# A change to a kernel

A Trainium2 kernel in raw Bass. Each change is traced through the code before it is run; then its result is given, and at the end why.

## The inputs

From the reference program:

~~~python
D_MODEL = 1024
BATCH = 1
SEQ = 128
DEPTH = 2
DEC_BATCH = 1
DEC_SEQ = 256
PAST_LEN = 128
GRID_W = 64
N_MIX = (DEPTH + 1) // 2
N_CONV = DEPTH // 2
MLA_HEADS = 8
MLA_NOPE = 64
MLA_ROPE = 32
MLA_V = 64
Q_LORA = 384
KV_LORA = 256
ROPE_BASE = 10000.0
Q_BLOCK = 128
RET_HEADS = 8
RET_DK = 64
RET_DV = 64
RET_CHUNK = 128
EVEN_SPLITS = (Q_LORA, KV_LORA, MLA_ROPE, RET_HEADS * RET_DK, RET_HEADS * RET_DK,
               RET_HEADS * RET_DV, RET_HEADS * RET_DV)
IN_EVEN = sum(EVEN_SPLITS)
MIX_WIDTH = MLA_HEADS * MLA_V + RET_HEADS * RET_DV
CONV_W = 3
D_FF = 2816
N_EXPERTS = 8
TOP_K = 2
D_FF_EXPERT = 2816
ALPHA = (2.0 * DEPTH) ** 0.25
BETA = (8.0 * DEPTH) ** -0.25
kernel_name = 'hybrid_mla_retention_shortconv_diffusion_step'
~~~

The reference program's inputs, by name, type and shape:

~~~text
x_prompt: float32 [1, 128, 1024]
x_sample: float32 [1, 256, 1024]
c: float32 [1, 1024]
cache_ckv: float32 [1, 1, 128, 256]
cache_kpe: float32 [1, 1, 128, 32]
state_ret_fwd: float32 [1, 1, 8, 64, 64]
state_ret_bwd: float32 [1, 1, 8, 64, 64]
c_ctx: float32 [1024]
w_mod: float32 [2, 1024, 6144]
b_mod: float32 [2, 6144]
ln_g: float32 [2, 2, 1024]
ln_b: float32 [2, 2, 1024]
w_in_mix: float32 [1, 1024, 2720]
q_a_gain: float32 [1, 384]
kv_a_gain: float32 [1, 256]
w_q_b: float32 [1, 384, 768]
w_kv_b: float32 [1, 256, 1024]
ret_decay_fwd: float32 [1, 8]
ret_decay_bwd: float32 [1, 8]
w_out_mix: float32 [1, 1024, 1024]
w_in_conv: float32 [1, 1024, 3072]
conv_w: float32 [1, 3, 1024]
w_out_conv: float32 [1, 1024, 1024]
ffn_gate: float32 [1, 1024, 2816]
ffn_up: float32 [1, 1024, 2816]
ffn_down: float32 [1, 2816, 1024]
router_w: float32 [1, 1024, 8]
router_b: float32 [1, 8]
exp_gate: float32 [1, 8, 1024, 2816]
exp_up: float32 [1, 8, 1024, 2816]
exp_down: float32 [1, 8, 2816, 1024]
~~~

## The kernel

This version passes the check below. Parts that the changes do not touch are left out, as marked.

~~~python
from contextlib import ExitStack
import numpy as np
import concourse.bass as bass
from concourse import mybir
from concourse.bass import ds
F32 = mybir.dt.float32
F32R = mybir.dt.float32r
I32 = mybir.dt.int32
ALU = mybir.AluOpType
ACT = mybir.ActivationFunctionType
AX = mybir.AxisListType.X
P = 128
D = 1024
KD = D // P
TILES = 3
T_ALL = TILES * P
PAST = 128
Q_LORA, KV_LORA, ROPE, NOPE, HEADS, DV = 384, 256, 32, 64, 8, 64
HD = HEADS * DV
KQ, KKV = Q_LORA // P, KV_LORA // P
IN_EVEN = Q_LORA + KV_LORA + ROPE + 4 * HD
FF = 2816
# ... lines 23 to 28 left out
C_Q, C_KV, C_PE = 0, Q_LORA, Q_LORA + KV_LORA
C_RQ = C_PE + ROPE
C_RK, C_RV, C_RG = C_RQ + HD, C_RQ + 2 * HD, C_RQ + 3 * HD
PROJ_CHUNKS = [(0, C_RQ // 2), (C_RQ // 2, C_RQ // 2), (C_RQ, 512), (C_RK, 512), (C_RV, 512), (C_RG, 512)]
RET_CHUNKS = range(2, 6)
UNIT = 2048
RAW = 3
SPLIT = 3
AHEAD = 2
PAIR = 256
PAIRS = FF // PAIR
PHASE_PAIRS = [range(0, 6), range(6, PAIRS)]
PHASE_DOWN = [[2] * len(p) for p in PHASE_PAIRS]
WIDE = 2 * PAIR
CHUNK_PAIRS = [(0, 1), (2, 3), (4, 5), (6, 7), (8, 9), (10,)]
PHASE_CHUNKS = [range(0, 3), range(3, 6)]
CHUNKS = len(CHUNK_PAIRS)
FFN_UNITS = 3 * PAIRS
GATHER_AT = FFN_UNITS - 5
MOD_CHUNKS = [(layer, v, h) for layer in (0, 1) for v in range(6) for h in (0, 1)]
MOD_FIRST = [0, 1, 2, 3]
MOD_IN_PROJ = [6, 7]
MOD_AFTER_PROJ = [8, 9]
# ... lines 52 to 62 stand in the diff
GATE_PLACE = [MOD_ORDER.index(g) for g in (4, 10, 16, 22)]
def _stream():
    out, at = [], {}
    def add(name, n, key=None):
        at[name if key is None else (name, key)] = len(out)
        out.extend((name, key, i) for i in range(n))
    def mods(chunks):
        for g in chunks:
            add("mod", 2, g)
# ... lines 72 to 78 left out
    mods(MOD_AFTER_MLA)
    for c in RET_CHUNKS:
        for h in (0, 1):
# ... lines 82 to 88 stand in the diff
        add("ffn", 1, u)
    mods([MOD_LN1])
    for n in range(12):
# ... lines 92 to 97 left out
STREAM, AT = _stream()
U_MOE = len(STREAM)
U_KV, U_QA, U_QB, U_OUT0, U_OUT1 = (AT[x] for x in ("kv", "qa", "qb", "out0", "out1"))
assert FFN_UNITS % RAW == 0 and FFN_UNITS % SPLIT == 0
def dense_unit(u):
    return AT["ffn", u]
# ... lines 104 to 138 left out
    at, cols = 0, {}
    for k, v in parts.items():
        cols[k] = (at, at + v.shape[1])
# ... lines 142 to 146 left out
def weight_unit(w, n, expert=None):
    def halves(mat, c0, width, k0, nk):
        half = (nk + 1) // 2
        src = mat.rearrange("(k p) n -> p k n", p=P)
        return [(b - a, src[:, k0 + a:k0 + b, c0:c0 + width]) for a, b in ((0, half), (half, nk))]
    def rows(mat, k0):
        src = mat.rearrange("(k p) n -> p k n", p=P)
        return [(1, src[:, k0 + a:k0 + a + 1, :]) for a in (0, 1)]
    def ffn(gate, up, down, i):
        for phase in (0, 1):
            pairs, downs = PHASE_PAIRS[phase], PHASE_DOWN[phase]
            if i < 2 * len(pairs):
                chunk = CHUNK_PAIRS[PHASE_CHUNKS[phase][i // 4]]
                c, k0 = chunk[0] * PAIR, 4 * (i % 2)
                if len(chunk) == 2:
                    return halves((gate, up)[i % 4 // 2], c, WIDE, k0, 4)
                return [(4, m.rearrange("(k p) n -> p k n", p=P)[:, k0:k0 + 4, c:c + PAIR]) for m in (gate, up)]
            i -= 2 * len(pairs)
            if i < len(downs):
                return rows(down, 2 * pairs[0] + 2 * i)
            i -= len(downs)
# ... lines 168 to 171 left out
        layer, v, half = MOD_CHUNKS[key]
# ... lines 173 to 188 left out
    name, key, _ = STREAM[n] if n < U_MOE else ("moe", None, 0)
    first, words = {"qa": (2 * HD, KQ * HD), "qb": (2 * HEADS * ROPE, KQ * HEADS * ROPE)}.get(name, (UNIT // 2, UNIT))
    if name == "proj":
        first, words = (c * PROJ_CHUNKS[key[0]][1] for c in (2, 4))
    return slice(0, first), slice(first, words)
def build(nc, t, outs):
    ctx = ExitStack()
    with ctx:
        sems = {}
        def sem(name):
            if name not in sems:
                sems[name] = ctx.enter_context(nc.semaphore(name))
            return sems[name]
        KB = 1024
# ... lines 203 to 205 left out
        ctx.enter_context(nc.sbuf_tensor("arena", [P, (arena_bytes - 64) // 4], F32))
        at = [base + 64]
# ... lines 208 to 220 left out
        R_X = region(12 * KB)
        X = place("X", [P, TILES, D], F32, R_X)
        R_H, R_G, R_P, R_Y = region(24 * KB), region(24 * KB), region(36 * KB), region(12 * KB)
# ... lines 224 to 244 left out
        hT = [place(f"hT_{x}", [P, KD, T_ALL], F32R, R_H, o * KB) for x, o in (("hi", 0), ("lo", 12))]
        tile_bytes, ret_cols = 4 * IN_EVEN, 4 * C_RQ
        ckvT = [place(f"ckvT_{x}", [P, KKV, 4 * P], F32R, R_P, ret_cols + o * KB) for x, o in (("hi", 0), ("lo", 4))]
        qnT = [place(f"qnT_{x}", [P, KQ, T_ALL], F32R, R_P, ret_cols + o * tile_bytes) for x, o in (("hi", 1), ("lo", 2))]
# ... lines 249 to 257 left out
        ln_rows = place("ln_rows", [P, 2, D], F32, R_G, 0)
# ... lines 259 to 283 left out
        m4_mid = [place(f"m4_mid_{x}", [P, 512], F32R, R_P, o * tile_bytes) for x, o in (("hi", 2), ("lo", 1))]
        gate_bias_mid = place("gate_bias_mid", [P, D], F32, R_P, 32640)
        prodT = [place(f"prodT_{x}", [P, 12, T_ALL], F32R, R_P, o * KB) for x, o in (("hi", 0), ("lo", 18))]
        byT = [place(f"byT_{x}", [P, KD, T_ALL], F32R, R_P, o * KB) for x, o in (("hi", 0), ("lo", 12))]
# ... lines 288 to 294 left out
        mixT = [place(f"mixT_{x}", [P, KD, T_ALL], F32R, R_H, o * KB) for x, o in (("hi", 0), ("lo", 12))]
# ... lines 296 to 323 left out
        ps = ctx.enter_context(nc.psum_tensor("ps", [P, 8, 512], F32))
        block = ctx.enter_context(nc.Block())
        def val(k, per, e):
            return k if e is None else e * per + k
        def act_split(act, n, e=None):
            s = n % SPLIT
            if n >= SPLIT:
                act.wait_ge(sem("w_used"), val(n - SPLIT + 1, FFN_UNITS, e))
            for part, cols in enumerate(unit_parts(n)):
                act.wait_ge(sem(f"raw_landed{n % RAW}_{part}"), val(16 * (n // RAW + 1), 16 * FFN_UNITS // RAW, e))
                nc.scalar.copy(w_hi[:, s, cols], raw[:, n % RAW, cols]).then_inc(sem("w_hi_ready"), 1)
        def dve_split(dve, n, e=None):
            s = n % SPLIT
            for part, cols in enumerate(unit_parts(n)):
                dve.wait_ge(sem("w_hi_ready"), val(2 * n + part + 1, 2 * FFN_UNITS, e))
                nc.vector.tensor_tensor(w_lo[:, s, cols], raw[:, n % RAW, cols], w_hi[:, s, cols].bitcast(F32),
# ... lines 340 to 347 stand in the diff
        class Routed:
            def __init__(self, eng, kind, name):
                self.eng, self.kind, self.name = eng, kind, name
                self.counts = [eng.alloc_register(f"{name}_count{e}") for e in range(N_EXP)]
                self.behind = [eng.alloc_register(f"{name}_{what}") for what in ("tiles", "scatters")]
# ... lines 353 to 359 left out
            def add(self, tiles):
                self.eng.reg_add(self.behind[0], self.behind[0], tiles)
                self.eng.reg_add(self.behind[1], self.behind[1], (1, 4, 6)[tiles - 1])
            def by_tiles(self, e, expert):
                eng, name = self.eng, self.name
                count, (tiles0, scat0) = self.counts[e], self.so_far()
                eng.br_lt(count, P + 1, on_true=f"{name}_one{e}", on_false=f"{name}_more{e}")
                with nc.body(f"{name}_one{e}", valid_engines=[self.kind]):
                    past = eng.mark_branch_hint_location()
                    expert(1, e, tiles0, scat0)
# ... lines 370 to 381 stand in the diff
        def split_in_loop(eng, one, u, e):
            if u + AHEAD < FFN_UNITS:
                if u:
                    one(eng, U_MOE + u + AHEAD, e)
            elif e < N_EXP - 1:
                one(eng, U_MOE + u + AHEAD, e)
        class Weights:
            def __init__(self, pe, n, e=None):
                pe.wait_ge(sem("w_ready"), val(2 * n + 2, 2 * FFN_UNITS, e))
                self.hi, self.lo = w_hi[:, n % SPLIT, :], w_lo[:, n % SPLIT, :]
            def used(self, ins):
                ins.then_inc(sem("w_used"), 1)
        def product3(out, a, b, start, stop):
            nc.tensor.matmul(out, a[0], b[0], start=start, stop=False)
            nc.tensor.matmul(out, a[0], b[1], start=False, stop=False)
            return nc.tensor.matmul(out, a[1], b[0], start=False, stop=stop)
# ... lines 398 to 401 left out
        def mod_sums(g):
            if g in MOD_MID:
                return proj[:, 2, 0:HD]
            return m4_last[MOD_LAST.index(g)][:, :] if g in MOD_LAST else m4[:, :]
        def gate_parts(g):
            return [x[:, :] for x in (m4_mid if g in MOD_MID else m4_parts)]
        ckv_dst, kpe_dst = outs[2], outs[3]
        @block.sync
        def _(sp):
            def load(n, e=None):
                for (nk, src), (part, cols) in zip(weight_unit(t, n, e), enumerate(unit_parts(n))):
# ... lines 413 to 415 left out
                    dst = raw[:, n % RAW, cols].rearrange("p (k n) -> p k n", k=nk)
# ... lines 417 to 445 left out
        def _(pool):
            step = [0]
            def chain(ins):
                step[0] += 1
                ins.then_inc(sem("pool_step"), 1)
                pool.wait_ge(sem("pool_step"), step[0])
            def get(dst, src, name):
                pool.dma_start(dst, src).then_inc(sem(name), 16)
            pool.wait_ge(sem("w_used"), 3)
            get(X[:, 0, :], t["x_prompt"][0], "x_in")
            get(X[:, 1:3, :], t["x_sample"][0].rearrange("(t p) d -> p t d", p=P), "x_in")
            pool.wait_ge(sem("w_used"), 2 * len(MOD_FIRST))
# ... lines 458 to 495 left out
            for k in range(4):
# ... lines 497 to 502 left out
                    pool.wait_ge(sem("x_full"), TILES * k)
# ... lines 504 to 507 left out
                if k < 2:
                    nl, nv = ((0, 5), (1, 2))[k]
                    pool.wait_ge(sem("post_done"), MOD_POSTS[GATE_PLACE[k] + 2])
                    get(gate_bias[:, :], t["b_mod"][nl][nv * D:(nv + 1) * D].unsqueeze(0).broadcast_to([P, D]), "gbias_in")
                for i in range(TILES):
                    if k == 3 and i == 2:
                        pool.wait_ge(sem("x_ready"), TILES * k + 1)
                        pool.wait_ge(sem("ln_rows_in"), 32 * (k + 1))
                        chain(pool.tensor_tensor(X[:, 0, :], X[:, 0, :], last_rows[:, 0, :], ALU.mult))
                        pool.tensor_tensor(X[:, 0, :], X[:, 0, :], last_rows[:, 1, :], ALU.add).then_inc(sem("y_ready0"), 1)
                    pool.wait_ge(sem("ln_var"), TILES * k + i + 1)
                    pool.tensor_tensor(mv[:, i, 3:4], mv[:, i, 2:3], cst("mhalf")[:, 0:1], ALU.pow).then_inc(sem("ln_pow"), 1)
# ... lines 520 to 543 stand in the diff
                        mm(ps[:, 6, :], st_cond[:, kc, :], w.hi[:, cols], start=kc == 0, stop=False)
                        last = mm(ps[:, 6, :], st_cond[:, kc, :], w.lo[:, cols], start=False, stop=kc == KD - 1)
                    w.used(last)
            def mod_post(g, conds=(0, 1)):
                place_ = MOD_ORDER.index(g)
                pe.wait_ge(sem("m4_ready"), place_ + 1)
                posts = MOD_POSTS[place_]
                if posts >= 1:
                    pe.wait_ge(sem("post_done"), posts)
                if g in GATES:
                    pe.wait_ge(sem("selrow_ready"), 1)
                    pe.wait_ge(sem("m4_lo"), GATES.index(g) + 1)
                    hi, lo = gate_parts(g)
# ... lines 557 to 563 left out
                            pe.wait_ge(sem("post_done"), posts + 1)
# ... lines 565 to 571 left out
            def modulations(chunks, flush=False):
                for g in chunks:
                    if pending:
                        mod_post(pending.pop())
                    mod_products(g)
                    pending.append(g)
                if flush and pending:
                    mod_post(pending.pop())
            def turn_x(k, tiles=range(TILES)):
                for i in tiles:
                    if k:
                        pe.wait_ge(sem("x_ready"), TILES * (k - 1) + i + 1)
                    for half in (0, 1):
                        for j in range(4):
                            kc = 4 * half + j
                            last = nc.tensor.transpose(ps[:, 2 * i + half, j * P:(j + 1) * P],
                                                       X[:, i, kc * P:(kc + 1) * P], ident)
                        last.then_inc(sem("xT_ready"), 1)
            def input_ready(k, i, half):
                pe.wait_ge(sem("hT_ready"), 2 * TILES * k + 2 * i + half + 1)
# ... lines 592 to 602 left out
            def begin(g):
                mod_products(g)
                pending.append(g)
# ... lines 606 to 632 left out
            pe.wait_ge(sem("post_done"), MOD_POSTS[MOD_ORDER.index(MOD_AFTER_MLA[0])])
# ... lines 634 to 731 left out
            def values(m):
                i, h = items[m]
                pe.wait_ge(sem("eT_ready"), m + 1)
                if h == 0:
                    if i == 0:
                        pe.wait_ge(sem("m4_ready"), MOD_ORDER.index(MOD_AFTER_MLA[0]) + 1)
                    elif i == 1:
                        pe.wait_ge(sem("post_done"), MOD_POSTS[MOD_ORDER.index(MOD_AFTER_MLA[0]) + 1])
                    else:
                        pe.wait_ge(sem("att_done"), 1)
                tiles = [0] if i == 0 else [1, 2, 3]
                for j, kt in enumerate(tiles):
                    v = V01[:, kt, :] if kt < 2 else V23[:, kt - 2, :]
                    last = mm(ps[:, 6 + i % 2, h * DV:(h + 1) * DV], ET[:, m % 2, j * P:(j + 1) * P],
                              v[:, h * DV:(h + 1) * DV], start=j == 0, stop=j == len(tiles) - 1)
                last.then_inc(sem("o_ready"), 1)
# ... lines 748 to 864 left out
            def turn_mix(chunks):
                for k in chunks:
                    if k >= 2:
                        pe.wait_ge(sem("mixT_ready"), k - 1)
                    for i in range(TILES):
# ... lines 870 to 896 stand in the diff
                if k == 4:
                    pe.wait_ge(sem("mix_ready"), TILES)
                    turn_mix(range(4, KD))
                if k >= 4:
                    pe.wait_ge(sem("mixT_ready"), k + 1)
# ... lines 902 to 912 stand in the diff
                single = tiles == 1
                acc = (lambda i, half: 2 + half) if single else all_banks
                def turn_prod(c):
# ... lines 916 to 923 stand in the diff
                        b = (7 if i == 2 else 6) if tiles == 3 else 6 + c % 2
                        o = (i % 2) * PAIR
# ... lines 926 to 929 left out
                for phase in (0, 1):
                    pairs = PHASE_PAIRS[phase]
                    waiting = []
                    for c in PHASE_CHUNKS[phase]:
# ... lines 934 to 952 stand in the diff
                            after_unit(u)
                            u += 1
                        waiting = list(CHUNK_PAIRS[c])
                    if not single:
                        pe.wait_ge(sem("prod_ready"), val(chunks0 + c + 1, per_chunk, e))
                    def ready(k):
# ... lines 959 to 986 stand in the diff
                for third in range(3):
                    w = Weights(pe, AT["conv", (f, third)])
                    for j in (0, 1):
                        if f:
                            pe.wait_ge(sem(("conv_c_in", "z_ready", "by_ready")[third]), 2 * (f - 1) + j + 1)
                        for k in range(KD):
                            cols = slice(k * 256 + j * P, k * 256 + (j + 1) * P)
# ... lines 994 to 1001 left out
                    if 3 * f + third in MOD_IN_CONV:
                        begin(MOD_IN_CONV[3 * f + third])
            def ready_conv(k):
                if k == 0:
# ... lines 1006 to 1016 stand in the diff
                    turn_x(3, (2,))
                for k in range(KD):
# ... lines 1019 to 1038 left out
            def gather(g, bank):
                pe.wait_ge(sem("sel_ready"), g + 1)
                for half in (0, 1):
                    cols = slice(half * 512, half * 512 + 512)
# ... lines 1043 to 1076 left out
            pe.wait_ge(sem("post_done"), MOD_POSTS[-1])
            def expert(tiles, e, tiles0, scat0):
# ... lines 1079 to 1097 left out
                def between(u):
# ... lines 1099 to 1109 left out
                            pe.wait_ge(sem("pT_lo"), val(PAIRS + PAIRS, PAIRS, e))
# ... lines 1111 to 1133 left out
        def _(act):
            split = splitter(lambda n: act_split(act, n))
            step = [0]
            def chain(ins):
# ... lines 1138 to 1150 stand in the diff
                    done = 2 * TILES * norm + n
                    cols = slice(i * P, (i + 1) * P)
                    act.wait_ge(sem("xT_ready"), done + 1)
                    if dst is None:
                        if n >= 2:
                            act.wait_ge(sem("hT_ready"), done - 1)
# ... lines 1157 to 1176 left out
            act.wait_ge(sem("post_done"), MOD_POSTS[len(MOD_FIRST)])
# ... lines 1178 to 1185 left out
                act.wait_ge(sem("w_used"), n + 1)
# ... lines 1187 to 1219 left out
                    act.wait_ge(sem("w_used"), done + 1)
# ... lines 1221 to 1243 left out
                    act.wait_ge(sem("w_used"), AT["proj", (RET_CHUNKS[chunk], half)] + 1)
# ... lines 1245 to 1296 left out
            for i in range(TILES):
                act.wait_ge(sem("ret_out"), i + 1)
                nc.scalar.copy(mix[1][:, i, :], ps[:, 3 + i, :]).then_inc(sem("ret_in"), 1)
            def mix_hi(chunks):
                for k in chunks:
                    act.wait_ge(sem("mix_turned"), k + 1)
                    nc.scalar.copy(mixT[0][:, k, :], ps[:, 6 + k % 2, 0:T_ALL]).then_inc(sem("mixT_hi"), 1)
            mix_hi(range(4))
            split(U_OUT0)
            split(U_OUT0 + 1)
            act.wait_ge(sem("small_out"), 16 * 4)
# ... lines 1308 to 1314 stand in the diff
                pairs0, chunks0 = (0, 0) if e is None else (PAIRS, CHUNKS)
                per, per_chunk = (None, None) if e is None else (PAIRS, CHUNKS)
                prod = hidden(e)
# ... lines 1318 to 1327 left out
                for phase in (0, 1):
                    waiting = []
                    for c in PHASE_CHUNKS[phase]:
                        wide = len(CHUNK_PAIRS[c]) == 2
# ... lines 1332 to 1337 left out
                                act.wait_ge(sem("w_used"), val(unit(u - 1) + 1, FFN_UNITS, e))
# ... lines 1339 to 1342 left out
                        waiting = list(CHUNK_PAIRS[c])
# ... lines 1344 to 1349 left out
            def dense_phase(phase, u):
                if phase == 0:
                    act.wait_ge(sem("w_used"), dense_unit(u - 1) + 1)
                    for i in (1, 2):
# ... lines 1354 to 1366 stand in the diff
                    split(unit)
                    for j in (0, 1):
# ... lines 1369 to 1371 left out
                        else:
                            act.wait_ge(sem("w_used"), unit + 1)
                        if third == 0:
                            if f:
                                act.wait_ge(sem("z_ready"), 2 * (f - 1) + j + 1)
                            nc.scalar.copy(conv_c[:, j, :], ps[:, m % 6, 0:T_ALL]).then_inc(sem("conv_c_in"), 1)
# ... lines 1378 to 1433 left out
                    act.wait_ge(sem("w_used"), val(expert_unit(u), FFN_UNITS, e))
# ... lines 1435 to 1446 left out
        def _(dve):
# ... lines 1448 to 1451 left out
            def chain(ins):
                step[0] += 1
                ins.then_inc(sem("dve_step"), 1)
                dve.wait_ge(sem("dve_step"), step[0])
            def mod_out(g, conds=(0, 1)):
                layer, v, half = MOD_CHUNKS[g]
                posts = MOD_POSTS[MOD_ORDER.index(g)]
                if v % 3 == 2:
                    if g in GATES:
                        hi, lo = gate_parts(g)
                        dve.wait_ge(sem("m4_ready"), MOD_ORDER.index(g) + 1)
# ... lines 1463 to 1465 left out
                    for cond in conds:
                        dve.wait_ge(sem("post_ready"), posts + cond + 1)
                        cols = slice(half * 512, half * 512 + 512)
                        bias = gate_bias_mid if g in MOD_MID else gate_bias_last if g in MOD_LAST else gate_bias
                        bank = 7 - cond if g in GATES else 7
                        tt(gate_bc[:, cond, cols], ps[:, bank, :], bias[:, cols], ALU.add).then_inc(sem("post_done"), 1)
                else:
# ... lines 1473 to 1475 left out
                    src = ps[:, 7, 0:8].rearrange("p (k c) -> p k c", c=2)
                    slot = 4 * layer + 2 * (v // 3) + v % 3
                    stt(mod_col[:, slot, 4 * half:4 * half + 4, :], src, float(v % 3), b, ALU.add, ALU.add).then_inc(sem("post_done"), 1)
            pending = []
            def modulations(chunks, flush=False):
                for g in chunks:
                    split(AT["mod", g])
                    if pending:
                        mod_out(pending.pop())
                    split(AT["mod", g] + 1)
                    pending.append(g)
                if flush and pending:
                    mod_out(pending.pop())
            def fold(k, posts):
                shift, scale = mod_col[:, 2 * (k + 1), :, :], mod_col[:, 2 * (k + 1) + 1, :, :]
                g, b = (cols1[:, 48 + 32 * v + 8 * k:56 + 32 * v + 8 * k].unsqueeze(2).broadcast_to([P, KD, 2]) for v in (0, 1))
                dve.wait_ge(sem("post_done"), posts)
                tmp = small[:, 16:32].rearrange("p (k c) -> p k c", c=2)
                chain(tt(tmp, scale, b, ALU.mult))
                chain(tt(shift, shift, tmp, ALU.add))
                tt(scale, scale, g, ALU.mult).then_inc(sem("folded"), 1)
            def full_rows(k, i):
                rows = ln_rows if k < 2 else ln_rows_late
# ... lines 1499 to 1505 stand in the diff
                    n = 2 * i + half
                    part = (slice(None), slice(4 * half, 4 * half + 4), slice(i * P, (i + 1) * P))
                    dve.wait_ge(sem("hT_hi"), 2 * TILES * norm + n + 1)
                    tt(hT[1][part], hf[:, n % 2, :, :], hT[0][part].bitcast(F32), ALU.subtract).then_inc(sem("hT_ready"), 1)
            def layer_norm(k, summed, ready):
                halves = lambda ap: ap.rearrange("p (a n) -> p a n", a=2)
                def weigh(i):
                    ready(i)
                    s, y, g = summed(i), halves(Y[:, i, :]), halves(gate_bc[:, min(i, 1), :])
                    chain(tt(y, s, g, ALU.mult))
                def moments(i):
                    if k:
                        dve.wait_ge(sem("x_full"), TILES * (k - 1) + i + 1)
                    else:
                        dve.wait_ge(sem("x_in"), 64)
                    alpha = 1.0 if k == 1 else ALPHA
                    chain(stt(X[:, i, :], X[:, i, :], alpha, Y[:, i, :], ALU.mult, ALU.add))
                    nc.vector.bn_stats(stats[:, i, 0, :], X[:, i, 0:512])
                    chain(nc.vector.bn_stats(stats[:, i, 1, :], X[:, i, 512:D]))
                    chain(nc.vector.bn_aggr(mv[:, i, 0:2], stats[:, i, :, :].rearrange("p a n -> p (a n)")))
                    ts(mv[:, i, 2:3], mv[:, i, 1:2], LN_EPS, None, ALU.add).then_inc(sem("ln_var"), 1)
                def normalise(i):
                    if k == 3 and i:
                        dve.wait_ge(sem("ln_rows_in"), 32 * (k + 1))
                        chain(stt(X[:, i, :], X[:, i, :], mv[:, i, 0:1], last_rows[:, 0, :], ALU.subtract, ALU.mult))
                        dve.wait_ge(sem("ln_pow"), TILES * k + i + 1)
                        stt(X[:, i, :], X[:, i, :], mv[:, i, 3:4], last_rows[:, 1, :], ALU.mult, ALU.add).then_inc(sem(f"y_ready{i}"), 1)
                        return
# ... lines 1534 to 1545 stand in the diff
                        dve.wait_ge(sem("acc_out"), (TILES - 1) * k + i + 1)
                    else:
                        dve.wait_ge(sem("w_used"), last_unit + 1)
# ... lines 1549 to 1551 left out
            for g, (src, o) in enumerate(((cond_hi, 0), (cond_lo, 0), (cond_hi, 8), (cond_lo, 8))):
                nc.vector.tensor_copy(st_cond[:, :, 32 * g:32 * g + 32],
                                      src[:, o:o + 8].bitcast(F32).unsqueeze(2).broadcast_to([P, KD, 32])).then_inc(sem("cond_ready"), 1)
# ... lines 1555 to 1674 left out
            def split_mod(g):
                split(AT["mod", g])
                split(AT["mod", g] + 1)
# ... lines 1678 to 1735 left out
            for m in range(6):
                if m % 2 == 0 and m >= 2:
                    dve.wait_ge(sem("ret_out"), m // 2)
                masked(m)
                if m == 1:
# ... lines 1741 to 1747 stand in the diff
                    tt(mixT[1][:, k, :], ps[:, 6 + k % 2, 0:T_ALL], mixT[0][:, k, :].bitcast(F32), ALU.subtract).then_inc(sem("mixT_ready"), 1)
            mix_lo(range(4))
            split(U_OUT0)
            for i in range(TILES):
                head_norm(i)
# ... lines 1753 to 1760 stand in the diff
                pairs0, chunks0 = (0, 0) if e is None else (PAIRS, CHUNKS)
                per, per_chunk = (None, None) if e is None else (PAIRS, CHUNKS)
                prod = hidden(e)
# ... lines 1764 to 1772 left out
                    last.then_inc(sem("pT_lo"), 1)
                u = 0
                for phase in (0, 1):
                    waiting = []
                    for c in PHASE_CHUNKS[phase]:
                        wide = len(CHUNK_PAIRS[c]) == 2
# ... lines 1779 to 1785 left out
                        dve.wait_ge(sem("w_used"), val(unit(u - 1) + 1, FFN_UNITS, e))
# ... lines 1787 to 1796 left out
                    after_phase(phase, u)
            def dense_phase(phase, u):
                if phase == 0:
# ... lines 1800 to 1806 stand in the diff
                        chain(stt(X[:, i, :], X[:, i, :], ALPHA, Y[:, i, :], ALU.mult, ALU.add))
# ... lines 1808 to 1821 stand in the diff
            for a in (0, P + 1, P + 2, T_ALL + 3):
                last = nc.vector.memset(zz[:, :, a:a + 1], 0.0)
                chain(last)
            cw = lambda tap, k: cols0[:, R_CONVW + tap * KD + k:R_CONVW + tap * KD + k + 1]
            for f in range(4):
                for third in range(3):
                    unit = AT["conv", (f, third)]
                    split(unit)
                    for j in (0, 1):
# ... lines 1831 to 1837 left out
                                dve.wait_ge(sem("w_used"), unit + 1)
# ... lines 1839 to 1849 left out
                        elif third == 2:
                            if j == 0:
                                dve.wait_ge(sem("conv_out"), 3 * f + third + 1)
                            else:
                                dve.wait_ge(sem("w_used"), unit + 1)
                            tt(conv_y[:, j, :], bank[:, 0:T_ALL], conv_y[:, j, :], ALU.mult).then_inc(sem("by_ready"), 1)
# ... lines 1856 to 1861 stand in the diff
                        mod_out(MOD_IN_CONV[n - 1])
                    if n in MOD_IN_CONV:
                        split_mod(MOD_IN_CONV[n])
            fold(2, MOD_POSTS[MOD_ORDER.index(22)])
            for g in MOD_LAST:
# ... lines 1867 to 1873 stand in the diff
            full_rows(2, 0)
            for m in range(6):
                nc.vector.memset(Y[:, m // 2, (m % 2) * 512:(m % 2) * 512 + 512], 0.0).then_inc(sem("y_added"), 1)
# ... lines 1877 to 1910 left out
            def gathered_lo(g, bank, s):
                for half in (0, 1):
                    cols = slice(s * P, (s + 1) * P)
# ... lines 1914 to 1990 left out
def kernel(**inputs):
# ... lines 1992 to 2004 left out
    outs = [nc.dram_tensor(f"out_{i}", s, mybir.dt.from_np(np.dtype(d)), kind="ExternalOutput").ap()
# ... lines 2006 to 2009 left out
~~~

## The check

Each version is built for the chip and then run in the instruction-level simulator with its race detector on. The run must end, and the outputs must be finite and agree with the reference within bounds. A version can fail by a data race, a semaphore race, a deadlock, NaN or inf, wrong values, a read of memory that it has not written, or a refusal by the build. The simulator fills memory that was never written with NaN and refuses most reads of bytes that still belong to an earlier tile.

## Change 1, to the kernel above

~~~diff
--- before.py
+++ after.py
@@ -52,11 +52,11 @@
 MOD_AFTER_MLA = [12]
 MOD_IN_RET = [4, 5, 13, 14]
 MOD_MID = MOD_AFTER_MLA + MOD_IN_RET
-MOD_LN0, MOD_LN1 = 15, 16
-MOD_IN_FFN = {1: 10, 3: 11}
+MOD_IN_FFN = {15: 10, 17: 11, 30: 15}
+MOD_LN1 = 16
 MOD_IN_CONV = {1: 17, 3: 18, 5: 19, 7: 20, 9: 21}
 MOD_LAST = [22, 23]
-MOD_ORDER = (MOD_FIRST + MOD_IN_PROJ + MOD_AFTER_PROJ + MOD_MID + [MOD_LN0] + list(MOD_IN_FFN.values()) + [MOD_LN1]
+MOD_ORDER = (MOD_FIRST + MOD_IN_PROJ + MOD_AFTER_PROJ + MOD_MID + list(MOD_IN_FFN.values()) + [MOD_LN1]
              + list(MOD_IN_CONV.values()) + MOD_LAST)
 GATES = (4, 5, 10, 11, 16, 17)
 MOD_POSTS = [sum(2 if MOD_CHUNKS[g][1] % 3 == 2 else 1 for g in MOD_ORDER[:i]) for i in range(len(MOD_ORDER) + 1)]
@@ -82,7 +82,6 @@
             add("proj", 1, (c, h))
     mods(MOD_IN_RET)
     add("out0", 4)
-    mods([MOD_LN0])
     for u in range(FFN_UNITS):
         if u in MOD_IN_FFN:
             mods([MOD_IN_FFN[u]])
@@ -340,8 +339,8 @@
                                         ALU.subtract).then_inc(sem("w_ready"), 1)
         def splitter(one):
             done = [0]
-            def upto(n):
-                while done[0] < min(n + AHEAD + 1, U_MOE + AHEAD + 1):
+            def upto(n, ahead=AHEAD):
+                while done[0] < min(n + ahead + 1, U_MOE + AHEAD + 1):
                     one(done[0])
                     done[0] += 1
             return upto
@@ -370,12 +369,12 @@
                     self.add(1)
                     eng.br(f"{name}_next{e}").branch_hint(past)
                 with nc.body(f"{name}_more{e}", valid_engines=[self.kind]):
-                    with eng.If(eng.snap(count, min_val=0, max_val=T_ALL) > 2 * P):
+                    with eng.If(eng.snap(count, min_val=0, max_val=T_ALL) < 2 * P + 1):
+                        expert(2, e, tiles0, scat0)
+                        self.add(2)
+                    with eng.Else():
                         expert(3, e, tiles0, scat0)
                         self.add(3)
-                    with eng.Else():
-                        expert(2, e, tiles0, scat0)
-                        self.add(2)
                     eng.nop()
                     eng.br(f"{name}_next{e}")
                 nc.switch_bb(f"{name}_next{e}")
@@ -520,24 +519,18 @@
                 if k == 2:
                     get(gate_bias_last[:, :], t["b_mod"][1][5 * D:6 * D].unsqueeze(0).broadcast_to([P, D]), "gbias_in")
                     get(rank_tab[:, :, :], t["ranks"].rearrange("p (a n) -> p a n", a=2), "ranks_in")
-                if k < 2:
-                    pool.wait_ge(sem("xT_ready"), 2 * TILES * (k + 2))
-                    pool.wait_ge(sem("ln_rows_in"), 32 * (k + 1))
-                    for i in range(TILES):
-                        chain(pool.tensor_tensor(X[:, i, :], X[:, i, :], ln_rows[:, 0, :], ALU.mult))
-                        pool.tensor_tensor(X[:, i, :], X[:, i, :], ln_rows[:, 1, :], ALU.add).then_inc(sem("x_full"), 1)
             pool.wait_ge(sem("small_out"), 16 * 4)
         @block.tensor
         def _(pe):
             mm = nc.tensor.matmul
             pending = []
-            def mod_products(g):
+            def mod_products(g, halves=(0, 1)):
                 place_ = MOD_ORDER.index(g)
-                if place_ >= 1:
+                if place_ >= 1 and 0 in halves:
                     pe.wait_ge(sem("m4_ready"), place_)
                     if MOD_ORDER[place_ - 1] in GATES:
                         pe.wait_ge(sem("post_done"), MOD_POSTS[place_])
-                for half in (0, 1):
+                for half in halves:
                     w = Weights(pe, AT["mod", g] + half)
                     for k in range(4):
                         kc, cols = 4 * half + k, slice(k * 512, (k + 1) * 512)
@@ -870,27 +863,49 @@
                         last = nc.tensor.transpose(ps[:, 6 + k % 2, i * P:(i + 1) * P],
                                                    mix[k // 4][:, i, (k % 4) * P:(k % 4 + 1) * P], ident)
                     last.then_inc(sem("mix_turned"), 1)
-            pe.wait_ge(sem("post_done"), MOD_POSTS[MOD_ORDER.index(MOD_LN0)])
+            pe.wait_ge(sem("post_done"), MOD_POSTS[MOD_ORDER.index(MOD_IN_FFN[15])])
             turn_mix(range(4))
-            def down(src, widths, unit, acc, tiles, first, last_phase, ready, e=None, by_tile=False):
+            def down(src, widths, unit, acc, tiles, first, last_phase, ready, e=None, by_tile=False, between=lambda: None):
+                def block(w, i, k, kk):
+                    for half in (0, 1):
+                        cols = slice(kk * D + half * 512, kk * D + half * 512 + 512)
+                        last = product3(ps[:, acc(i, half), :], [x[:, k + kk, i * P:(i + 1) * P] for x in src],
+                                        (w.hi[:, cols], w.lo[:, cols]), first and k + kk == 0,
+                                        last_phase and k + kk == sum(widths) - 1)
+                    return last
                 k = 0
-                for u, nk in enumerate(widths):
+                apart = len(widths) - (2 if by_tile else 0)
+                for u, nk in enumerate(widths[:apart]):
                     w = Weights(pe, unit + u, e)
                     for kk in range(nk):
                         ready(k + kk)
-                    tiled = by_tile and u == len(widths) - 1
-                    order = [(i, kk) for kk in range(nk) for i in range(tiles)]
-                    for i, kk in sorted(order) if tiled else order:
-                        for half in (0, 1):
-                            cols = slice(kk * D + half * 512, kk * D + half * 512 + 512)
-                            last = product3(ps[:, acc(i, half), :], [x[:, k + kk, i * P:(i + 1) * P] for x in src],
-                                            (w.hi[:, cols], w.lo[:, cols]), first and k + kk == 0,
-                                            last_phase and k + kk == sum(widths) - 1)
-                        if tiled and kk == nk - 1 and i < tiles - 1:
-                            last.then_inc(sem("acc_out"), 1)
+                    for kk in range(nk):
+                        for i in range(tiles):
+                            last = block(w, i, k, kk)
                     k += nk
                     w.used(last)
                     yield u
+                if not by_tile:
+                    return
+                both = [None, None]
+                for i in range(tiles):
+                    at = k
+                    for j, nk in enumerate(widths[apart:]):
+                        if i == 0:
+                            both[j] = Weights(pe, unit + apart + j, e)
+                            for kk in range(nk):
+                                ready(at + kk)
+                        for kk in range(nk):
+                            last = block(both[j], i, at, kk)
+                        at += nk
+                        if i == tiles - 1:
+                            both[j].used(last)
+                            if j == 0:
+                                between()
+                    if i < tiles - 1:
+                        last.then_inc(sem("acc_out"), 1)
+                yield apart
+                yield apart + 1
             def all_banks(i, half):
                 return 2 * i + half
             def ready_mix(k):
@@ -902,11 +917,12 @@
                 elif k == 0:
                     pe.wait_ge(sem("ret_in"), TILES)
                     pe.wait_ge(sem("mixT_ready"), 4)
-            for _ in down(mixT, [2] * 4, U_OUT0, all_banks, TILES, True, True, ready_mix, by_tile=True):
+            for _ in down(mixT, [2] * 4, U_OUT0, all_banks, TILES, True, True, ready_mix, by_tile=True,
+                          between=lambda: turn_x(1, (0,))):
                 pass
-            begin(MOD_LN0)
+            turn_x(1, (1,))
             def ffn(src, unit, tiles, e, before_unit=lambda u: None, before_tile=lambda u, i: None,
-                    after_unit=lambda u: None, after_phase=lambda phase: None):
+                    after_unit=lambda u: None, after_phase=lambda phase: None, between=lambda: None):
                 pairs0, chunks0 = (0, 0) if e is None else (PAIRS, CHUNKS)
                 per, per_chunk = (None, None) if e is None else (PAIRS, CHUNKS)
                 prod = hidden(e)
@@ -916,8 +932,8 @@
                     pe.wait_ge(sem("prod_ready"), val(chunks0 + min(c // 2, CHUNKS - 1) + 1, per_chunk, e))
                     cols = c % 2 * PAIR
                     prev = c - 1 if tiles == 3 else c - 2
-                    if e is None and c == 0:
-                        pe.wait_ge(sem("post_done"), MOD_POSTS[MOD_ORDER.index(MOD_LN1)])
+                    if e is None and c == PHASE_PAIRS[1][0]:
+                        pe.wait_ge(sem("post_done"), MOD_POSTS[MOD_ORDER.index(MOD_IN_FFN[30])])
                     if pairs0 + prev >= 0 and prev >= 0:
                         pe.wait_ge(sem("pT_lo"), val(pairs0 + prev + 1, per, e))
                     for i in range(tiles):
@@ -934,19 +950,32 @@
                         wide = len(CHUNK_PAIRS[c]) == 2
                         if c > PHASE_CHUNKS[phase][0]:
                             pe.wait_ge(sem("sg_ready"), val(chunks0 + c, per_chunk, e))
-                        for q in range(4 if wide else 2):
-                            half, part = q % 2, q // 2
+                        def halves(w, q, i):
+                            half, b = q % 2, q // 2 * tiles + i
+                            for k in range(4):
+                                out = ps[:, b, :] if wide else ps[:, b, :].rearrange("p (s n) -> p s n", s=2)
+                                ws = [x[:, k * WIDE:(k + 1) * WIDE] if wide else
+                                      x.rearrange("p (s k n) -> p k s n", s=2, k=4)[:, k] for x in (w.hi, w.lo)]
+                                last = product3(out, [x[:, 4 * half + k, i * P:(i + 1) * P] for x in src], ws,
+                                                half == 0 and k == 0, half == 1 and k == 3)
+                            return last
+                        first_two = e is None and c == 0
+                        if first_two:
+                            both = [None, None]
+                            for i in range(tiles):
+                                for q in (0, 1):
+                                    if i == 0:
+                                        both[q] = Weights(pe, unit(q), e)
+                                    before_tile(q, i)
+                                    last = halves(both[q], q, i)
+                                    if i == tiles - 1:
+                                        both[q].used(last)
+                            u = 2
+                        for q in range(2 if first_two else 0, 4 if wide else 2):
                             before_unit(u)
                             w = Weights(pe, unit(u), e)
                             for i in range(tiles):
-                                before_tile(u, i)
-                                b = part * tiles + i
-                                for k in range(4):
-                                    out = ps[:, b, :] if wide else ps[:, b, :].rearrange("p (s n) -> p s n", s=2)
-                                    ws = [x[:, k * WIDE:(k + 1) * WIDE] if wide else
-                                          x.rearrange("p (s k n) -> p k s n", s=2, k=4)[:, k] for x in (w.hi, w.lo)]
-                                    last = product3(out, [x[:, 4 * half + k, i * P:(i + 1) * P] for x in src], ws,
-                                                    half == 0 and k == 0, half == 1 and k == 3)
+                                last = halves(w, q, i)
                             w.used(last)
                             if waiting:
                                 turn_prod(waiting.pop(0))
@@ -959,28 +988,34 @@
                         if k % 2 == 0:
                             pe.wait_ge(sem("pT_lo"), val(pairs0 + pairs[0] + k // 2 + 1, per, e))
                     for d_ in down(prodT, PHASE_DOWN[phase], unit(u), acc, tiles, phase == 0 or not single,
-                                   phase == 1 or not single, ready, e, by_tile=e is None and phase == 1):
+                                   phase == 1 or not single, ready, e, by_tile=e is None and phase == 1,
+                                   between=between):
                         if waiting:
                             turn_prod(waiting.pop(0))
                         after_unit(u + d_)
+                        before_unit(u + d_ + 1)
                     u += len(PHASE_DOWN[phase])
                     after_phase(phase)
             def dense_phase(phase):
                 if phase == 0:
                     pe.wait_ge(sem("dense_in"), TILES)
             def dense_mods(u):
-                if 1 <= u <= 4 and pending:
+                if u - 1 in MOD_IN_FFN and pending:
                     finish()
                 if u in MOD_IN_FFN:
+                    pe.wait_ge(sem("pT_lo"), len(PHASE_PAIRS[0]) if u < 20 else PAIRS)
                     begin(MOD_IN_FFN[u])
             def dense_input(u, i):
-                if u == 0 and i < 2:
-                    turn_x(1, (0, 1) if i == 0 else (2,))
-                if u < 2:
-                    input_ready(1, i, u)
-            ffn(hT, dense_unit, TILES, None, dense_mods, dense_input, after_phase=dense_phase)
-            begin(MOD_LN1)
-            turn_x(2)
+                if i == 1 and u == 1:
+                    turn_x(1, (2,))
+                input_ready(1, i, u)
+            ffn(hT, dense_unit, TILES, None, dense_mods, dense_input, after_phase=dense_phase,
+                between=lambda: turn_x(2, (0,)))
+            turn_x(2, (1,))
+            mod_products(MOD_LN1, (0,))
+            turn_x(2, (2,))
+            mod_products(MOD_LN1, (1,))
+            pending.append(MOD_LN1)
             input_ready(2, TILES - 1, 1)
             m = 0
             for f in range(4):
@@ -1006,11 +1041,12 @@
                     pe.wait_ge(sem("by_lo"), KD)
             for g in MOD_LAST:
                 mod_products(g)
-            for _ in down(byT, [2] * 4, U_OUT1, all_banks, TILES, True, True, ready_conv, by_tile=True):
+            for _ in down(byT, [2] * 4, U_OUT1, all_banks, TILES, True, True, ready_conv, by_tile=True,
+                          between=lambda: turn_x(3, (0,))):
                 pass
             mod_post(MOD_LAST[0], (0,))
             pe.wait_ge(sem("rtr_in"), 32)
-            turn_x(3, (0, 1))
+            turn_x(3, (1,))
             for i in range(TILES):
                 pe.wait_ge(sem("hf_ready"), 3 * 2 * TILES + 2 * i + 2)
                 if i == 1:
@@ -1138,13 +1174,15 @@
                 step[0] += 1
                 ins.then_inc(sem("act_step"), 1)
                 act.wait_ge(sem("act_step"), step[0])
+            def mod_copy(g):
+                act.wait_ge(sem("w_used"), AT["mod", g] + 2)
+                dst = gate_parts(g)[0] if g in GATES else mod_sums(g)
+                nc.scalar.copy(dst, ps[:, 6, :]).then_inc(sem("m4_ready"), 1)
             def modulations(chunks):
                 for g in chunks:
                     split(AT["mod", g])
                     split(AT["mod", g] + 1)
-                    act.wait_ge(sem("w_used"), AT["mod", g] + 2)
-                    dst = gate_parts(g)[0] if g in GATES else mod_sums(g)
-                    nc.scalar.copy(dst, ps[:, 6, :]).then_inc(sem("m4_ready"), 1)
+                    mod_copy(g)
             def modulate(norm, shift, scale, dst=None):
                 for n in range(2 * TILES):
                     i, half = n // 2, n % 2
@@ -1308,7 +1346,8 @@
             mix_hi(range(4, KD))
             split(U_OUT0 + 2)
             split(U_OUT0 + 3)
-            modulations([MOD_LN0])
+            split(dense_unit(0))
+            split(dense_unit(1))
             act.wait_ge(sem("folded"), 1)
             modulate(1, 2, 3)
             def ffn(unit, tiles, e, splits, after_phase):
@@ -1354,13 +1393,16 @@
                         nc.scalar.copy(Y[:, i, :].rearrange("p (a n) -> p a n", a=2),
                                        ps[:, 2 * i:2 * i + 2, :]).then_inc(sem("dense_in"), 1)
             def dense_splits(u):
+                split(dense_unit(u), 1 if u in MOD_IN_FFN else AHEAD)
                 if u in MOD_IN_FFN:
-                    modulations([MOD_IN_FFN[u]])
-                split(dense_unit(u))
+                    mod_copy(MOD_IN_FFN[u])
+                    split(dense_unit(u))
             ffn(dense_unit, TILES, None, dense_splits, dense_phase)
-            modulations([MOD_LN1])
+            split(AT["mod", MOD_LN1])
+            split(AT["mod", MOD_LN1] + 1)
             act.wait_ge(sem("folded"), 2)
             modulate(2, 4, 5)
+            mod_copy(MOD_LN1)
             for f in range(4):
                 for third in range(3):
                     unit = AT["conv", (f, third)]
@@ -1499,7 +1541,7 @@
                 dve.wait_ge(sem("xT_ready"), 2 * TILES * (k + 2))
                 dve.wait_ge(sem("ln_rows_in"), 32 * (k + 1))
                 tt(X[:, i, :], X[:, i, :], rows[:, 0, :], ALU.mult).then_inc(sem("x_scaled"), 1)
-                dve.wait_ge(sem("x_scaled"), TILES * (k - 2) + i + 1)
+                dve.wait_ge(sem("x_scaled"), TILES * k + i + 1)
                 tt(X[:, i, :], X[:, i, :], rows[:, 1, :], ALU.add).then_inc(sem("x_full"), 1)
             def input_lo(norm, i):
                 for half in (0, 1):
@@ -1534,12 +1576,23 @@
                     dve.wait_ge(sem("ln_pow"), TILES * k + i + 1)
                     ts(X[:, i, :], X[:, i, :], mv[:, i, 0:1], mv[:, i, 3:4], ALU.subtract, ALU.mult).then_inc(sem("x_ready"), 1)
                 def follow(i):
-                    if k < 2:
-                        input_lo(k + 1, i)
+                    input_lo(k + 1, i)
                 weigh(0), moments(0)
                 weigh(1), normalise(0), moments(1)
-                weigh(2), normalise(1), follow(0), moments(2)
-                follow(1), normalise(2), follow(2)
+                if k == 0:
+                    normalise(1), follow(0)
+                    split(dense_unit(1), 0)
+                    weigh(2), follow(1), moments(2), normalise(2), follow(2)
+                elif k == 1:
+                    normalise(1)
+                    weigh(2), follow(0), moments(2), follow(1), normalise(2)
+                    split(AT["mod", MOD_LN1] + 1, 0)
+                    follow(2)
+                elif k == 2:
+                    normalise(1)
+                    weigh(2), moments(2), normalise(2)
+                else:
+                    weigh(2), normalise(1), moments(2), normalise(2)
             def sums_ready(k, last_unit):
                 def wait(i):
                     if i < TILES - 1:
@@ -1741,7 +1794,7 @@
                     mod_out(MOD_IN_RET[2])
                     split_mod(MOD_IN_RET[3])
             mod_out(MOD_IN_RET[3])
-            fold(0, MOD_POSTS[MOD_ORDER.index(MOD_LN0)])
+            fold(0, MOD_POSTS[MOD_ORDER.index(MOD_IN_FFN[15])])
             def mix_lo(chunks):
                 for k in chunks:
                     dve.wait_ge(sem("mixT_hi"), k + 1)
@@ -1753,8 +1806,7 @@
             split(U_OUT0 + 1)
             mix_lo(range(4, KD))
             split(U_OUT0 + 2)
-            split(U_OUT0 + 3)
-            split_mod(MOD_LN0)
+            split(U_OUT0 + 3, 1)
             acc = lambda i: ps[:, 2 * i:2 * i + 2, :]
             layer_norm(0, acc, sums_ready(0, U_OUT0 + 3))
             def ffn(unit, tiles, e, splits, after_phase):
@@ -1800,7 +1852,8 @@
                     dve.wait_ge(sem("w_used"), dense_unit(u - 1) + 1)
                     nc.vector.tensor_copy(Y[:, 0, :].rearrange("p (a n) -> p a n", a=2), acc(0)).then_inc(sem("dense_in"), 1)
                     dve.wait_ge(sem("dense_in"), TILES)
-                    dve.wait_ge(sem("post_done"), MOD_POSTS[MOD_ORDER.index(MOD_LN1)])
+                    mod_out(MOD_IN_FFN[17])
+                    dve.wait_ge(sem("post_done"), MOD_POSTS[MOD_ORDER.index(MOD_IN_FFN[30])])
                     dve.wait_ge(sem("x_full"), TILES)
                     for i in range(TILES):
                         chain(tt(Y[:, i, :], Y[:, i, :], gate_bc[:, min(i, 1), :], ALU.mult))
@@ -1808,14 +1861,15 @@
             def dense_splits(u):
                 if u in MOD_IN_FFN:
                     split_mod(MOD_IN_FFN[u])
-                split(dense_unit(u))
-                if u == 1:
-                    mod_out(MOD_LN0)
-                    fold(1, MOD_POSTS[MOD_ORDER.index(MOD_LN0) + 1])
-                elif u - 1 in MOD_IN_FFN:
-                    mod_out(MOD_IN_FFN[u - 1])
+                split(dense_unit(u), 1 if u == FFN_UNITS - 1 else AHEAD)
+                if u == 16:
+                    mod_out(MOD_IN_FFN[15])
+                elif u == 31:
+                    mod_out(MOD_IN_FFN[30])
+                    fold(1, MOD_POSTS[MOD_ORDER.index(MOD_LN1)])
+                elif 6 <= u < 6 + TILES:
+                    full_rows(0, u - 6)
             ffn(dense_unit, TILES, None, dense_splits, dense_phase)
-            split_mod(MOD_LN1)
             layer_norm(1, acc, sums_ready(1, dense_unit(FFN_UNITS - 1)))
             spans = ((0, 0, P), (P + 2, P, 2 * P))
             zz = zpad[:, :, :]
@@ -1856,6 +1910,8 @@
                             dve.wait_ge(sem("by_hi"), k + 1)
                             tt(byT[1][:, k, :], conv_y[:, j, :], byT[0][:, k, :].bitcast(F32), ALU.subtract).then_inc(sem("by_lo"), 1)
                     n = 3 * f + third
+                    if n in (2, 4, 6):
+                        full_rows(1, n // 2 - 1)
                     if n == 0:
                         mod_out(MOD_LN1)
                     elif n - 1 in MOD_IN_CONV:
@@ -1867,7 +1923,7 @@
                 split(AT["mod", g])
                 split(AT["mod", g] + 1)
             for u in range(4):
-                split(U_OUT1 + u)
+                split(U_OUT1 + u, AHEAD if u < 3 else 1)
             layer_norm(2, acc, sums_ready(2, U_OUT1 + 3))
             split(U_MOE)
             mod_out(MOD_LAST[0], (0,))
~~~

### Trace

1. The hunks, in order.
 - Constants: `MOD_IN_FFN = {15: 10, 17: 11, 30: 15}`. `MOD_LN0` is gone, and `MOD_ORDER` now runs ...14, 10, 11, 15, 16.
 - `_stream`: `mods([MOD_LN0])` goes, so two units between out0 and ffn disappear.
 - `splitter`: `upto(n, ahead=AHEAD)`.
 - `by_tiles`: the If/Else branches swap, with the condition `< 2 * P + 1`.
 - Pool: the X scaling that raised `x_full` is removed; on the PE, `mod_products` gains `halves`.
 - PE `down`: the last two units interleave by tile, with a `between` callback. PE `ffn`: the first two dense units interleave by tile. `turn_x` calls are spread out.
 - PE `dense_mods`, `dense_input`, `turn_prod`: new waits on `pT_lo` and `post_done`, banks 6 and 7.
 - ACT: `mod_copy`. `modulations([MOD_LN0])` becomes `split(dense_unit(0))`, `split(dense_unit(1))`. `dense_splits` and the LN1 part change.
 - DVE: `full_rows` serves k = 0 and 1, `x_scaled` count `TILES * k + i + 1`. `layer_norm` order, `fold` waits, `dense_splits` and `split(..., 0 or 1)` change.

2. Stream numbering. With the LN0 modulation gone, `add("out0", 4)` is followed directly by ffn unit 0. Let D0 = `dense_unit(0)` = U_OUT0 + 4. No mods come before u = 15, so dense units 1, 2, 3 are D0+1, D0+2, D0+3. Every unit is used once on the PE and adds one to `w_used`, in stream order, so `w_used` >= D0 means everything through U_OUT0+3 is used.

3. Modulation order and posts. `fold(0, ...)` covers slots 2 and 3 (layer 0, v 3 and 4: chunks 6 to 9), which precede chunk 10. `fold(1, ...)` covers slots 4 and 5 (chunks 12 to 15) and follows `mod_out(MOD_IN_FFN[30])` with the count before 16. Both counts fit. The Pool's `GATE_PLACE[0] + 2` still means after 4 and 5, and `GATE_PLACE[1] + 2` after 10 and 11.

4. `before_unit` on the PE. Phase 0 has 12 chunk units (0 to 11) and downs 12 to 17. The down loop calls `before_unit(u + d_ + 1)`, so 15 and 17 are reached and 18 is reached twice; the second call finds `pending` empty. Phase 1 has 18 to 27 and downs 28 to 32. Unit 30 is reached after unit 29, and `finish()` at 31 runs before the generator resumes.

5. Bank 6 for these modulations. Does a transposed product still sit there? Pairs 4 and 5 turn after units 12 and 13, so `pT_lo` >= 6 at u = 15 can be met. Pair 10 turns after unit 28, so `pT_lo` >= 11 at u = 30 can be met. `turn_prod(6)` waits for the posts of 10 and 11. This closes with `pe.wait_ge(sem("pT_lo"), ...)`.

6. Out-projection and `between`. For i = 2, j = 0, the PE has already raised `acc_out` for tiles 0 and 1. `turn_x(1, (0,))` needs `x_ready` >= 1. The DVE reaches `normalise(0)` after `weigh(0)`, `moments(0)`, `weigh(1)`, which need of the out-projection only those two `acc_out` counts. Banks 0 and 1 were read by `weigh(0)` before that x_ready. No cycle here.

7. ACT between the out-projection and `modulate(1, 2, 3)`. The printed order is `split(U_OUT0 + 2)`, `split(U_OUT0 + 3)`, `split(dense_unit(0))`, `split(dense_unit(1))`, wait `folded`, `modulate`. The ACT splitter runs `while done[0] < min(n + ahead + 1, ...)` with ahead = 2, so `split(n)` processes units through n + 2. Each unit runs `act.wait_ge(sem("w_used"), val(n - SPLIT + 1, ...))` with SPLIT = 3.
 - `split(U_OUT0 + 2)`: through D0; needs `w_used` >= D0 - 2.
 - `split(U_OUT0 + 3)`: through D0+1; needs `w_used` >= D0 - 1.
 - `split(dense_unit(0))`: through D0+2; needs `w_used` >= D0, met when U_OUT0+3 is used.
 - `split(dense_unit(1))`: through D0+3; needs `w_used` >= D0+3-2 = D0+1.
 The last is met only when dense unit 0 has been used. Can the PE use dense unit 0 without `modulate(1)`?

8. PE side of that wait. In `ffn`, `first_two` holds for e None and c = 0. Unit 0 is released by `if i == tiles - 1: both[q].used(last)`, at i = 2. Before that, `before_tile(0, 0)` runs `input_ready(1, 0, 0)`, waiting `hT_ready` >= 2*3*1 + 0 + 0 + 1 = 7. At i = 2 it waits for 11. Those increments come from DVE `input_lo(1, i)`, `.then_inc(sem("hT_ready"), 1)`, each behind `dve.wait_ge(sem("hT_hi"), 2 * TILES * norm + n + 1)`, thus 7 for the first. `hT_hi` is the high half of hT, which ACT's `modulate` for norm 1 produces; its increment line is left out, but the low part subtracts `hT[0]`, the array that call fills.
 ACT is one queue, and `modulate(1, 2, 3)` follows the blocked `split(dense_unit(1))`. The ring is: ACT waits `w_used` >= D0+1; PE waits `hT_ready` >= 7; DVE waits `hT_hi` >= 7; that waits on ACT.

9. Could the old code have had the same ring? There `modulations([MOD_LN0])` split through mod+3 = dense unit 1 and for these splits needed only the first modulation unit used, which has no hT operand. The DVE side of this change keeps the distance: `split(U_OUT0 + 3, 1)` stops at D0 and `split(dense_unit(1), 0)` at D0+1. The ACT calls carry no `ahead` argument, so they run two units farther than the DVE. Could another increment raise `w_used`? The only printed one is `Weights.used`, and each unit is counted once everywhere (`AT["mod", g] + 2` means both halves used). The ring stands.

10. LN1 place on ACT. `split(AT["mod", MOD_LN1] + 1)` covers mod+3 and needs `w_used` >= mod+1. PE runs `mod_products(MOD_LN1, (0,))` after `turn_x(2, (1,))`, with no norm-2 hT operand. The DVE raises x_ready for tiles 0 and 1 before `weigh(2)`. No ring there.

11. X rows on the DVE. `full_rows(0, i)` at u = 6, 7, 8 waits `xT_ready` >= 12, given by `turn_x(1, (2,))` in the first dense units. `x_scaled` runs 1 to 3, 4 to 6, then 7 on for k = 2, matching `TILES * k + i + 1`. `dense_phase(0)` waits `x_full` >= 3 after those calls. The removed Pool block's increments are all replaced.

12. By-tiles swap. `count < 257` to 2 tiles and otherwise 3 is the same split as `> 256` reversed. No change in meaning.

13. Weighing. The modulation, bank and `x_full` changes hold on the printed counts. The ACT wait in step 7 depends on no timing: three queues block one another on every schedule, in the first dense unit, before any output is written. The forecast is a deadlock.

Verdict before the run: it deadlocks (chance of passing: 4 in 100).

### Result

The version deadlocked.

~~~text
DeadlockException: Deadlock detected!
simulate(): machine quiescent with 35 timeline(s) still parked — deadlock:
  core 0 I-1796: parked on SemWait { wait: SyncWait { sync_type: semaphore, id: 139, ant_name: Some("ln_var"), wait_mode: sem_ge_imm, wait_value: Some(3), wait_reg: None }, receive_overhead_ns: 35 }
  core 0 I-33480: parked on SemWait { wait: SyncWait { sync_type: semaphore, id: 114, ant_name: Some("w_used"), wait_mode: sem_ge_imm, wait_value: Some(46), wait_reg: None }, receive_overhead_ns: 4 }
  core 0 I-3547: parked on SemWait { wait: SyncWait { sync_type: semaphore, id: 120, ant_name: Some("hT_ready"), wait_mode: sem_ge_imm, wait_value: Some(7), wait_reg: None }, receive_overhead_ns: 29 }
  core 0 I-364: parked on SemWait { wait: SyncWait { sync_type: semaphore, id: 109, ant_name: Some("w
~~~

## Trying a fix

Steps 7 and 8 found this ring. The message's `w_used` 46 is likely ACT's D0+1, `hT_ready` 7 the PE's; Pool's `ln_var` 3 is a consequence. The text is cut there. Removing `split(dense_unit(1))` suffices; `split(dense_unit(0))` must stay, guarding `mixT`, which shares `hT`'s bytes.

~~~diff
--- before.py
+++ after.py
@@ -1348,5 +1348,4 @@
             split(U_OUT0 + 3)
             split(dense_unit(0))
-            split(dense_unit(1))
             act.wait_ge(sem("folded"), 1)
             modulate(1, 2, 3)
~~~

ACT now splits through D0+2, needing only `w_used` >= D0, which the PE reaches without `modulate(1, 2, 3)`. That wait also puts every read of `mixT` before `hT` is overwritten. `dense_splits(1)` should split D0+3 later, after dense unit 0 is used. The left-out order of splits and product turns, and a race the deadlock hid, remain the risks; passing is likely. Chance of passing: 83 in 100.

The patched version failed with a data race.

~~~text
RaceCondition: Single-core race (core 0)
WRITE(w_hi_50) without proper synchronization with prior op READ(w_hi_50) which is PE instruction #2034, but this WRITE is only synchronized with PE instructions through #2017.
Prior Instruction I-4198 :  PE Matmult out=[dt.float32@ps_set+1024:[[4096, 128], [1, 512]]] in=[dt.float32r@w_hi_50_set:[[6144, 128], [1, 512]], dt.float32r@prodT_lo_119_set+2432:[[4608, 128], [1, 128]]] start_tensor_calc=False stop_tensor_calc=False tile_size=(128, 128) tile_position=(0, 0) 
Current Instruction I-33639 : ACT TensorCopy wait:S[raw_landed0_0]>=352 out=[dt.float32r@w_hi_50_set:[[6144, 128], [1, 1024]]] in=[dt.float32@raw_49_set:[[6144, 128], [1, 1024]]]  update:S[w_hi_ready]++1
~~~

### A second try, on top of the first

The first fault is gone; it hid this one. The read of `prodT_lo` at 2432 = 6*384 + 128, bank 2, is the PE's fourth down unit, tile 1: dense 15 of phase 0. ACT's `raw_landed0_0` >= 352 = 16*22 means n = 63, slot 0, freed by unit 60. The change put two modulation units before dense 15, so with 45 likely for D0 they are 60 and 61, dense 15 is 62 and belongs in slot 2. `Weights(pe, unit + u, e)` adds 3 to `unit(12)` and takes unit 60. PE #2017 fits the first modulation unit's release: eight products of the second and nine of dense 15 follow. The entries 15, 17 and 30 of `MOD_IN_FFN` broke contiguity. Each down unit needs its own index, in the interleaved pair too; a mapping from `ffn` supplies it, while plain offsets stay for the projections.

~~~diff
--- before.py
+++ after.py
@@ -875,7 +875,8 @@
                     return last
                 k = 0
+                nth = unit if callable(unit) else lambda d: unit + d
                 apart = len(widths) - (2 if by_tile else 0)
                 for u, nk in enumerate(widths[:apart]):
-                    w = Weights(pe, unit + u, e)
+                    w = Weights(pe, nth(u), e)
                     for kk in range(nk):
                         ready(k + kk)
@@ -893,5 +894,5 @@
                     for j, nk in enumerate(widths[apart:]):
                         if i == 0:
-                            both[j] = Weights(pe, unit + apart + j, e)
+                            both[j] = Weights(pe, nth(apart + j), e)
                             for kk in range(nk):
                                 ready(at + kk)
@@ -988,5 +989,5 @@
                         if k % 2 == 0:
                             pe.wait_ge(sem("pT_lo"), val(pairs0 + pairs[0] + k // 2 + 1, per, e))
-                    for d_ in down(prodT, PHASE_DOWN[phase], unit(u), acc, tiles, phase == 0 or not single,
+                    for d_ in down(prodT, PHASE_DOWN[phase], lambda d: unit(u + d), acc, tiles, phase == 0 or not single,
                                    phase == 1 or not single, ready, e, by_tile=e is None and phase == 1,
                                    between=between):
~~~

Each dense down unit now waits for and reads its own stream index, so dense 15 reads slot 2 and ACT's write of slot 0 follows its last reader. `u` stays fixed while the generator runs, and the expert indices should stay contiguous. The later waits then fall on the right `w_ready` counts. The remaining risk lies in the rest of the dense layer and the spread norms, which the run had not reached. Chance of passing: 80 in 100.

The patched version passed the check.

The run passes with all hunks together, so the `nth(u)` and `nth(apart + j)` hunks are not proven singly; it was not run on a chip. The patch cures both faults and gives up splitting D0+3 before `modulate`. The first try's "must stay" is false: `xT_ready` already holds each `hT` tile behind that tile's `mixT` reads, so the split is not needed as that guard. D0 rests on left-out lines.

## Why change 1 failed

Splits on ACT's one queue may run ahead of `modulate` only as far as units whose waits need no output of that call. In the passing kernel the reach was the same index, `dense_unit(0)` + 1 of that stream, but behind a modulation unit that reads no `hT`. The rule comes from the code's semaphore arithmetic. A chip would hang too: the Trainium skill's page on debugging hangs lists unsatisfiable semaphore waits among the causes.

The second rule is that an offset from a unit's index is valid only over a contiguous run of the stream. Earlier, the modulations stood before dense units 1 and 3, outside the runs that `down` walks.

The trace in hindsight. The forecast was right; steps 7 and 8 decided it with the real ring. Step 2's "Every unit is used once on the PE" is false, though its conclusion about the ring stands: `w_used` still rises once per unit, but at dense 15 to 17 and 30 to 32 `down` took the weights of the wrong ones. Step 9's "each unit is counted once everywhere" holds only as a count of increments. At 30 the same happens as at 15 and 17: `dense_unit(28) + 2` is chunk 15's first half.

Step 9's "mod+3 = dense unit 1" is false too: in the old stream chunk 10 stood before dense unit 1, so mod+3 was that chunk's first half.

Step 13's "modulation, bank and `x_full` changes hold" therefore fails for the modulations. That missed fault lay behind the deadlock: the first try's run showed it as a data race, and the patched version passed. Step 8's `hT_hi` producer rested on a left-out line. Step 13's "before any output is written" is likely false: ACT passes `act.wait_ge(sem("small_out"), 16 * 4)` before these splits, and by its name that semaphore counts finished output DMAs, whose lines are left out.

To carry over. When a prefetching split is moved ahead of the work that produces a matmul's input, compute the farthest unit it reaches and check that no unit it waits on needs that input. When stream entries are inserted between units, also check every `unit + u` that assumes they are contiguous.
